# A change to a kernel

A Trainium2 kernel in raw Bass. Each change is traced through the code before it is run; then its result is given, and at the end why.

## The inputs

From the reference program:

~~~python
D_MODEL = 1024
BATCH = 1
SEQ = 256
DEPTH = 2
BRANCH_WIDTH = 512
N_BRANCHES = 3
HEAD_DIM = 64
NSA_HEADS = BRANCH_WIDTH // HEAD_DIM
NSA_KV_GROUPS = 2
NSA_GROUP = NSA_HEADS // NSA_KV_GROUPS
NSA_WIDTH = NSA_HEADS * HEAD_DIM
CMP_LEN = 32
CMP_STRIDE = 16
SLC_BLOCK = 64
SLC_TOPN = 16
WINDOW = 512
CMP_HIDDEN = 256
Q_BLOCK = 128
CONV_WIDTH = BRANCH_WIDTH
CONV_K = 3
RET_HEADS = 4
RET_HEAD_DIM = BRANCH_WIDTH // RET_HEADS
RET_WIDTH = RET_HEADS * RET_HEAD_DIM
RET_CHUNK = 128
ROPE_BASE = 10000.0
D_FF = 3584
N_EXPERTS = 8
TOP_K = 2
N_DENSE = (DEPTH + 1) // 2
N_MOE = DEPTH // 2
LN_EPS = 1e-5
ALPHA = (2.0 * DEPTH) ** 0.25
BETA = (8.0 * DEPTH) ** -0.25
SPLIT_SIZES = (NSA_WIDTH, 6 * NSA_KV_GROUPS * HEAD_DIM, 3 * NSA_HEADS,
               CONV_WIDTH, CONV_WIDTH, CONV_WIDTH,
               RET_WIDTH, RET_WIDTH, RET_WIDTH, RET_WIDTH,
               N_BRANCHES * D_MODEL)
IN_COLS = sum(SPLIT_SIZES)
_drawn_inputs = setup_inputs
def setup_inputs(seed: int = 0) -> dict:
    key = jax.random.key(seed)
    ks = jax.random.split(key, 24)
    f32 = jnp.float32
    def nrm(k, shape, scale):
        return jax.random.normal(k, shape, f32) * scale
    L = DEPTH
    return {
        "x": nrm(ks[0], (BATCH, SEQ, D_MODEL), 1.0),
        "w_in": nrm(ks[1], (L, D_MODEL, IN_COLS), D_MODEL ** -0.5),
        "cmp_pos": nrm(ks[2], (L, 2, CMP_LEN, HEAD_DIM), 0.1),
        "cmp_w1": nrm(ks[3], (L, 2, CMP_LEN * HEAD_DIM, CMP_HIDDEN), (CMP_LEN * HEAD_DIM) ** -0.5),
        "cmp_b1": nrm(ks[4], (L, 2, CMP_HIDDEN), 0.01),
        "cmp_w2": nrm(ks[5], (L, 2, CMP_HIDDEN, HEAD_DIM), CMP_HIDDEN ** -0.5),
        "cmp_b2": nrm(ks[6], (L, 2, HEAD_DIM), 0.01),
        "conv_w": nrm(ks[7], (L, CONV_K, CONV_WIDTH), CONV_K ** -0.5),
        "ret_gn_g": 1.0 + nrm(ks[8], (L, RET_WIDTH), 0.01),
        "ret_gn_b": nrm(ks[9], (L, RET_WIDTH), 0.01),
        "w_br": nrm(ks[10], (L, N_BRANCHES, BRANCH_WIDTH, D_MODEL), BETA * BRANCH_WIDTH ** -0.5),
        "w_out": nrm(ks[11], (L, D_MODEL, D_MODEL), BETA * D_MODEL ** -0.5),
        "ln1_g": 1.0 + nrm(ks[12], (L, D_MODEL), 0.01),
        "ln1_b": nrm(ks[13], (L, D_MODEL), 0.01),
        "ln2_g": 1.0 + nrm(ks[14], (L, D_MODEL), 0.01),
        "ln2_b": nrm(ks[15], (L, D_MODEL), 0.01),
        "ffn_gate": nrm(ks[16], (N_DENSE, D_MODEL, D_FF), D_MODEL ** -0.5),
        "ffn_up": nrm(ks[17], (N_DENSE, D_MODEL, D_FF), D_MODEL ** -0.5),
        "ffn_down": nrm(ks[18], (N_DENSE, D_FF, D_MODEL), BETA * D_FF ** -0.5),
        "moe_router": nrm(ks[19], (N_MOE, D_MODEL, N_EXPERTS), D_MODEL ** -0.5),
        "moe_gate": nrm(ks[20], (N_MOE, N_EXPERTS, D_MODEL, D_FF), D_MODEL ** -0.5),
        "moe_up": nrm(ks[21], (N_MOE, N_EXPERTS, D_MODEL, D_FF), D_MODEL ** -0.5),
        "moe_down": nrm(ks[22], (N_MOE, N_EXPERTS, D_FF, D_MODEL), BETA * D_FF ** -0.5),
    }
def setup_inputs(seed=0):
    import zlib
    import numpy as np
    out = dict(_drawn_inputs(seed))
    spreads = {}
    factors = {'cmp_pos': 8.0,
     'cmp_b1': 41.564,
     'cmp_b2': 37.054,
     'ret_gn_g': 34.754,
     'ret_gn_b': 33.178,
     'ln1_g': 2.925,
     'ln2_g': 3.163,
     'ln2_b': 2.989,
     'ln1_b': 4.248}
    for name, (base, spread) in spreads.items():
        noise = np.random.default_rng([zlib.crc32(name.encode()), seed]).standard_normal(out[name].shape)
        drawn = base * np.exp(spread * noise) if base else spread * noise
        out[name] = __import__('jax').numpy.asarray(drawn.astype(out[name].dtype))
    for name, factor in factors.items():
        out[name] = (out[name] * factor).astype(out[name].dtype)
    return out
~~~

## The kernel

This version passes the check below. Parts that the changes do not touch are left out, as marked.

~~~python
from contextlib import ExitStack
import numpy as np
import concourse.bass as bass
from concourse import mybir
F32 = mybir.dt.float32
F32R = mybir.dt.float32r
BF16 = mybir.dt.bfloat16
I32 = mybir.dt.int32
U32 = mybir.dt.uint32
ALU = mybir.AluOpType
ACT = mybir.ActivationFunctionType
AX_X = mybir.AxisListType.X
P = 128
D = 1024
T = 256
TT = T // P
L = 2
DK = D // P
WB = 512
# ... lines 20 to 37 left out
SUB = 2048
MIX = 46
FFN = 6 * NB
LAYER = MIX + FFN
MOE0 = LAYER + MIX
RING = 3
RAW = 6
# ... lines 45 to 47 left out
SB = 2
TB = 4
YB = 6
# ... lines 51 to 53 left out
SCATTER = (YB, MB, TB, TB + 1)
# ... lines 55 to 65 left out
COMPRESS = (2, 4, 6, 8)
# ... lines 67 to 75 left out
C_W = C_FOLD + ZN
# ... lines 77 to 85 left out
class Chain:
    def __init__(self, eng, sem):
        self.eng, self.sem, self.n = eng, sem, 0
    def mark(self, ins):
        ins.then_inc(self.sem, 1)
        self.n = self.n + 1
    def wait(self):
        self.eng.wait_ge(self.sem, self.n)
# ... lines 94 to 96 left out
def trunk(nc, wstream, x, consts, constb, small, ln, router, out):
    with ExitStack() as ctx:
        def sb(name, shape, dt=F32):
            return ctx.enter_context(nc.sbuf_tensor(name, shape, dt))
        def sem(name):
            return ctx.enter_context(nc.semaphore(name))
        raw = sb("raw", [P, RAW, SUB])
        w_hi = sb("w_hi", [P, RING, SUB], F32R)
        w_lo = sb("w_lo", [P, RING, SUB], F32R)
        xT_hi = sb("xT_hi", [P, DK, T], F32R)
        xT_lo = sb("xT_lo", [P, DK, T], F32R)
        act_hi = sb("act_hi", [P, DK, T], F32R)
        act_lo = sb("act_lo", [P, DK, T], F32R)
        wr2 = sb("wr2", [P, DK, 2 * NE], F32R)
        X = sb("X", [P, TT, D])
        merged = sb("merged", [P, DK, T])
# ... lines 113 to 122 left out
        rv = sb("rv", [P, TT, WB])
        rg = sb("rg", [P, 4, T])
        G = sb("G", [P, 4, T])
        soft = sb("soft", [P, 2, D])
# ... lines 127 to 136 left out
        cst = sb("cst", [P, C_W])
# ... lines 138 to 140 left out
        stat = sb("stat", [P, 64])
# ... lines 142 to 152 left out
        x_rows = nc.dram_tensor("x_rows", (T, D), F32, kind="Internal").ap()
        eps = sb("eps", [P, 1])
        PS = ctx.enter_context(nc.psum_tensor("PS", [P, 8, 512], F32))
        ident = cst[:, C_ID:C_ID + P]
        decay = cst[:, C_DEC:C_DEC + RH * 256].rearrange("p (h c) -> p h c", h=RH)
        cosT = cst[:, C_COS:C_COS + T]
        sinT = cst[:, C_SIN:C_SIN + T]
        iota = cst[:, C_IOTA:C_IOTA + P]
        iota8 = cst[:, C_IOTA8:C_IOTA8 + NE]
        tri8 = cst[:, C_TRI8:C_TRI8 + NE * NE].rearrange("p (a b) -> p a b", a=NE)
        valid = cst[:, C_VALID:C_VALID + TT * NC].rearrange("p (t n) -> p t n", t=TT)
# ... lines 164 to 166 left out
        before = cb[:, B_LT:B_LT + P]
        ones = cb[:, B_ONE:B_ONE + P]
        token = cb[:, B_TOK:B_TOK + 2 * TT].rearrange("p (t n) -> p t n", t=TT)
        fold = cst[0:ZS, C_FOLD:C_FOLD + ZN]
        z = act_hi[:, :, :].rearrange("p a t -> p (a t)")[:, 0:12 * P].rearrange(
            "p (v r h g q) -> p h v g r q", h=2, v=2, g=3, r=8)
        zs = act_hi[:, :, :].rearrange("p a t -> p (a t)")[:, 0:12 * P].rearrange("p (v r c) -> p v r c", v=2, r=8)
        rqT, rkT = bufA, bufB[:, :, 2:T + 2]
        inn = kT[:, :, :, :].rearrange("p a g t -> p (a g t)")[:, 0:768].rearrange("p (b c) -> p b c", b=2)
        onorm = qT[:, :, :].rearrange("p a t -> p (a t)").rearrange("p (t c) -> p t c", t=TT)
        silu, hidden = bufA, bufB[:, :, 2:T + 2]
        silu_e = bufA[:, :, :].rearrange("p a t -> p (a t)")[:, 0:512]
# ... lines 179 to 185 stand in the diff
        acc = merged[:, :, :].rearrange("p a t -> p (a t)").rearrange("p (t d) -> p t d", t=TT)
        xe_hi = xT_hi[:, :, 0:P]
        xe_lo = xT_lo[:, :, 0:P]
        hT_hi = act_hi[:, :, :].rearrange("p a t -> p (a t)")[:, 0:512]
        hT_lo = act_lo[:, :, :].rearrange("p a t -> p (a t)")[:, 0:512]
        hL_hi = xT_hi[:, 0:4, P:2 * P]
        hL_lo = xT_lo[:, 0:4, P:2 * P]
        wr = bufA[:, 0, 0:DK * NE].rearrange("p (k c) -> p k c", k=DK)
        logits = PS[:, SB + 1:TB + 2:2, 0:2 * NE]
        landed = [sem(f"landed{i}") for i in range(RAW)]
        half_done, hi_done, lo_done = sem("half_done"), sem("hi_done"), sem("lo_done")
        part_hi, part_rdy, warm_rdy = sem("part_hi"), sem("part_rdy"), sem("warm_rdy")
        sub_used = sem("sub_used")
        half_unit = sem("half_unit")
        act_free, dve_free = sem("act_free"), sem("dve_free")
        const_in, lnp_in, wr_in, out_dma = (sem(n) for n in ("const_in", "lnp_in", "wr_in", "out_dma"))
        const_rdy = sem("const_rdy")
        id_in, pos_in = sem("id_in"), sem("pos_in")
        x_in = [sem(f"x_in{t}") for t in range(TT)]
# ... lines 205 to 210 stand in the diff
            sem(n) for n in ("s_ps", "max_rdy", "exp_rdy", "prob_rdy", "pt_ps", "ptA_rdy", "ptD_rdy", "av_ps",
                             "yA_hi", "yA_lo"))
        yB_hi, yB_lo = sem("yB_hi"), sem("yB_lo")
        rs_ps, inn_rdy, ra_ps, gvar_rdy, gstd_rdy, on_rdy, rt_ps, tanh_rdy, yC_rdy, yC_hi, yC_lo = (
            sem(n) for n in ("rs_ps", "inn_rdy", "ra_ps", "gvar_rdy", "gstd_rdy", "on_rdy",
                             "rt_ps", "tanh_rdy", "yC_rdy", "yC_hi", "yC_lo"))
        rot_rdy = sem("rot_rdy")
        m_rdy, m_hi, m_lo = sem("m_rdy"), sem("m_hi"), sem("m_lo")
        tok_ps, first_ps, half_ps = sem("tok_ps"), sem("first_ps"), sem("half_ps")
        var_rdy, std_rdy = sem("var_rdy"), sem("std_rdy")
        silu_rdy, hid_ff, hT_hi_rdy, hT_rdy = (sem(n) for n in ("silu_rdy", "hid_ff", "hT_hi_rdy", "hT_rdy"))
        wr_hi_rdy, wr_rdy, log_ps, cnt_in, cnt_ps, table_rdy, wts_rdy, pool_chain = (
            sem(n) for n in ("wr_hi_rdy", "wr_rdy", "log_ps", "cnt_in", "cnt_ps", "table_rdy", "wts_rdy", "pool_chain"))
        router_exp, router_exped = sem("router_exp"), sem("router_exped")
        pick_rdy, back_rdy, gather_ps, xe_hi_rdy, xe_rdy, bt_ps, bt_rdy = (
            sem(n) for n in ("pick_rdy", "back_rdy", "gather_ps", "xe_hi_rdy", "xe_rdy", "bt_ps", "bt_rdy"))
        rows_ps, rows_rdy, rows_out, rows_in = (sem(n) for n in ("rows_ps", "rows_rdy", "rows_out", "rows_in"))
        esilu_rdy, ehid_rdy, et_ps, ehT_hi, ehT_rdy, y_hi_rdy, y_rdy, scat_ps, acc_rdy = (
            sem(n) for n in ("esilu_rdy", "ehid_rdy", "et_ps", "ehT_hi", "ehT_rdy", "y_hi_rdy", "y_rdy", "scat_ps", "acc_rdy"))
        act_chain, dve_chain = sem("act_chain"), sem("dve_chain")
        block = ctx.enter_context(nc.Block())
        @block.sync
        def _(sp):
            sp.dma_start(ident, consts[:, C_ID:C_ID + P]).then_inc(id_in, 16)
            for t in range(TT):
                sp.dma_start(X[:, t, :], x[t * P:(t + 1) * P, :]).then_inc(x_in[t], 16)
            for c in range(2):
                at = slice(c * SUB // 2, (c + 1) * SUB // 2)
                sp.dma_start(raw[:, 0, at], wstream[0][:, at]).then_inc(landed[0] if c else part_in, 16)
            for t in range(1, RAW):
                sp.dma_start(raw[:, t], wstream[t]).then_inc(landed[t], 16)
                if t == 2:
                    sp.dma_start(sm[:, 0, 0:S_B1], small[0][:, 0:S_B1]).then_inc(pos_in, 16)
                if t == 3:
                    sp.dma_start(cst[:, P:C_W], consts[:, P:C_W]).then_inc(const_in, 16)
# ... lines 246 to 248 left out
            rest = NSUBS - RAW
            def load(slot, src, index):
                sp.wait_ge(lo_done, index - RAW + 1)
                sp.dma_start(raw[:, slot], src).then_inc(landed[slot], 16)
            with sp.Fori(0, rest // RAW) as i:
                for c in range(RAW):
                    t = i * RAW + (RAW + c)
                    load(c, wstream[bass.ds(t, 1)].rearrange("a p c -> (a p) c"), t)
            for t in range(RAW + rest // RAW * RAW, NSUBS):
                load(t % RAW, wstream[t], t)
            sp.wait_ge(table_rdy, 2)
            extra = sp.value_load(table[0:1, NX:NX + 1], min_val=0, max_val=NX)
            with sp.If(extra > 0):
                with sp.Fori(0, extra) as i:
                    e = sp.value_load(table[0:1, bass.ds(i, 1)], min_val=0, max_val=NE - 1)
                    with sp.Fori(0, FFN // RAW) as b:
                        for c in range(RAW):
                            t = e * FFN + b * RAW + (MOE0 + c)
                            load((NSUBS + c) % RAW, wstream[bass.ds(t, 1)].rearrange("a p c -> (a p) c"),
                                 i * FFN + b * RAW + (NSUBS + c))
            for c in range(2):
                load((NSUBS + c) % RAW, wstream[c], extra * FFN + (NSUBS + c))
        @block.tensor
        def _(pe):
# ... lines 273 to 275 left out
            def fm_first(bank, slot, n, ready):
                o = PS[:, bank, n * T:(n + 1) * T]
                for k in range(DK):
                    ready(k)
                    at = slice(k * 2 * P + n * P, k * 2 * P + (n + 1) * P)
# ... lines 281 to 283 left out
            def fm_first_low(o, slot, n, ready):
                for k in range(DK):
                    ready(k)
                    at = slice(k * 2 * P + n * P, k * 2 * P + (n + 1) * P)
                    last = mm(o, w_hi[:, slot, at], xT_lo[:, k, :], start=False, stop=(k == DK - 1))
                return last
            def first_unit(n, bank, slot, ready=None):
# ... lines 291 to 301 left out
                o = fm_first(bank, slot, 0, high_ready)
                fm_first_low(o, slot, 0, low_ready)
                return fm_first_low(fm_first(bank, slot, 1, both_ready), slot, 1, both_ready)
            def fm_unit(bank, slot, chunks, rhs_hi, rhs_lo, nk, cols, middle=None):
                for n, c in enumerate(chunks):
                    if n and middle:
                        middle()
                    o = PS[:, bank, n * T:(n + 1) * T]
# ... lines 310 to 386 left out
            def mixer(l):
# ... lines 388 to 409 left out
                def compress(s):
                    kv, half = divmod(COMPRESS.index(s), 2)
# ... lines 412 to 516 left out
                def ret_scores(h):
                    bank = SB + h % 2
# ... lines 519 to 523 left out
                    mm(PS[:, bank, T:T + P], rkT[:, h, P:T], rqT[:, h, P:T], start=True, stop=True).then_inc(rs_ps, 1)
# ... lines 525 to 541 left out
                def branch(s, b):
                    half = (s - BRANCH0 - 6 * b) // 5
# ... lines 544 to 576 left out
                for s in range(MIX):
# ... lines 578 to 602 left out
                    elif s < OUT0:
                        b, n = divmod(s - BRANCH0, 6)
# ... lines 605 to 610 left out
            def dense():
                f0 = MIX
                def up(b, s, which, first=False):
                    banks = (0, 1) if which == "gate" else (6, 7)
                    for n in range(2):
# ... lines 616 to 621 left out
                        fm_unit(banks[n], (static[0] + n) % RING, (0, 1), xT_hi, xT_lo, DK,
                                2 * P).then_inc(sub_used, 1)
                    static[0] += 2
                def down(b, s, first=False, final=False):
                    def lhs(k, t):
                        return act_hi[:, k, t * P:(t + 1) * P], act_lo[:, k, t * P:(t + 1) * P]
# ... lines 628 to 650 left out
            def router_high(t):
# ... lines 652 to 654 left out
                for k in range(DK):
                    mm(logits[:, t, :], xT_hi[:, k, t * P:(t + 1) * P], wr2[:, k, :], start=(k == 0), stop=False)
            def router_logits():
                router_high(1)
                for t in range(TT):
                    for k in range(DK):
                        if k % 4 == 0:
                            pe.wait_ge(xT_rdy, TT * 2 * 3 + 2 * t + k // 4 + 1)
                        last = mm(logits[:, t, :], xT_lo[:, k, t * P:(t + 1) * P], wr2[:, k, :], start=False,
                                  stop=(k == DK - 1))
# ... lines 665 to 667 left out
                m = [chosen_b[:, t, :] for t in range(TT)]
                mm(PS[:, 0, 0:NE], before, m[0], start=True, stop=True)
                mm(PS[:, 0, NE:2 * NE], before, m[1], start=True, stop=False)
                mm(PS[:, 0, NE:2 * NE], ones, m[0], start=False, stop=True)
# ... lines 672 to 686 stand in the diff
                    last = mm(PS[:, SB, 0:2], pick_b[:, t, :], token[:, t, :], start=(t == 0), stop=(t == TT - 1))
                last.then_inc(rows_ps, 1)
            def gathered(i):
                pe.wait_ge(rows_in, i * 16)
                for k in range(DK):
                    last = nc.tensor.transpose(PS[:, TB + k // 4, (k % 4) * P:(k % 4 + 1) * P],
                                               xg[:, k * P:(k + 1) * P], ident)
# ... lines 694 to 703 stand in the diff
                    return hT_hi[:, k * P:(k + 1) * P], hT_lo[:, k * P:(k + 1) * P]
                def lhs_last(k, t):
                    return hL_hi[:, k, :], hL_lo[:, k, :]
                def up_half(s, at, bank, n):
                    sub_ready(s)
                    tm_block([(bank, 0, 0)], at % RING, lhs_x, range(4 * n, 4 * n + 4), 512, n == 0,
                             n == 1).then_inc(sub_used, 1)
                def hidden_transposes(n):
                    pe.wait_ge(ehid_rdy, n + 1)
                    for c in range(4):
                        last = nc.tensor.transpose(PS[:, YB, c * P:(c + 1) * P], hidden_e[:, c * P:(c + 1) * P], ident)
# ... lines 715 to 742 left out
                def scatter(i):
                    pe.wait_ge(bt_rdy, i + 1)
                    for n in range(4):
                        c, t = divmod(n, 2)
                        if t == 0:
                            pe.wait_ge(y_rdy, i * 2 + (c + 1))
                        o, to, of = PS[:, SCATTER[n], :], backT[:, t * P:(t + 1) * P], slice(c * 512, (c + 1) * 512)
                        mm(o, to, y_hi[:, of], start=True, stop=False)
                        mm(o, to, y_lo[:, of], start=False, stop=True).then_inc(scat_ps, 1)
                with pe.Fori(0, n_items) as i:
                    s0 = i * FFN + MOE0
                    pe.wait_ge(xe_rdy, i * 2 + 1)
                    up_half(s0, MOE0, 0, 0)
                    pe.wait_ge(xe_rdy, i * 2 + 2)
                    up_half(s0 + 1, MOE0 + 1, 0, 1)
                    scatter(i)
                    up_half(s0 + 2, MOE0 + 2, 1, 0)
                    up_half(s0 + 3, MOE0 + 3, 1, 1)
                    body(i * NB, s0 + 4, MOE0 + 4, i)
                    with pe.Fori(1, NB - 2) as b:
                        body(i * NB + b, s0 + b * 6 + 4, MOE0 + 4)
                    body(i * NB + (NB - 2), s0 + (FFN - 8), MOE0 + 4, last=True)
                    gathered(i + 1)
                    down(i * NB + (NB - 1), s0 + (FFN - 2), MOE0 + 4, False, True, lhs_last)
                pe.wait_ge(xe_rdy, n_items * 2 + 2)
# ... lines 768 to 780 left out
        def _(act):
            activate = nc.scalar.activation
            chain = Chain(act, act_chain)
            def split(at, k=0):
                act.wait_ge(landed[at % RAW], (k + (at // RAW + 1)) * 16)
                if at >= RING:
                    act.wait_ge(sub_used, k * 6 + (at - RING + 1))
                src = raw[:, at % RAW]
                activate(w_hi[:, at % RING, 0:SUB // 2], src[:, 0:SUB // 2], ACT.Copy).then_inc(half_done, 1)
                activate(w_hi[:, at % RING, SUB // 2:SUB], src[:, SUB // 2:SUB], ACT.Copy).then_inc(hi_done, 1)
            def split_first():
                for c in range(4):
                    at = slice(c * SUB // 4, (c + 1) * SUB // 4)
                    if c % 2 == 0:
                        act.wait_ge(landed[0] if c else part_in, 16)
                    activate(w_hi[:, 0, at], raw[:, 0, at], ACT.Copy).then_inc(
                        (part_hi, part_hi, half_done, hi_done)[c], 1)
            def norm(n):
                if n == 3:
                    act.wait_ge(wr_in, 16)
                    activate(wr2[:, :, 0:NE], wr, ACT.Copy).then_inc(wr_hi_rdy, 1)
                for t in range(TT if n else 0):
                    act.wait_ge(var_rdy, TT * (n - 1) + t + 1)
# ... lines 804 to 814 stand in the diff
                activate(xT_hi[:, 4 * c:4 * c + 4, t * P:(t + 1) * P],
                         PS[:, NORM_BANKS[b], :].rearrange("p (k t) -> p k t", k=4), ACT.Copy).then_inc(xT_hi_rdy, 1)
            def load_norm(n):
                act.dma_start(lnp[:, :, :], ln[n - 1].partition_broadcast(P)).then_inc(lnp_in, 16)
            def mixer(l):
# ... lines 820 to 822 left out
                def after(s):
# ... lines 824 to 827 left out
                    if s == 0:
# ... lines 829 to 832 left out
                        for kv in range(2):
                            last = activate(z[:, 0, kv, 2].rearrange("p r q -> p q r"),
                                            sm[:, l, S_POS + kv * P:S_POS + (kv + 1) * P].rearrange(
                                                "p (q r) -> p q r", r=8), ACT.Copy)
                        last.then_inc(z_hi_rdy, 1)
                    act.wait_ge(sub_used, base + s + 1)
                    if s in (1, 3):
                        c = s - 1
                        activate(qT[:, c:c + 2], pa(HEAD[s]), ACT.Copy).then_inc(act_free, 1)
                    elif s == 0:
                        for g in range(NG):
                            for par in range(2):
                                activate(z[par * DH:(par + 1) * DH, 0, :, g].rearrange("p v r q -> p v q r"),
                                         pa(0)[g * DH:(g + 1) * DH, :, par::2].rearrange("p v (q r) -> p v q r", r=8),
                                         ACT.Copy).then_inc(z_hi_rdy, 1)
                    elif s == 5:
                        for g in range(NG):
                            for half in range(2):
                                last = activate(kT[half * DH:(half + 1) * DH, :, g, :], pa(3)[g * DH:(g + 1) * DH],
                                                ACT.Copy)
                        last.then_inc(act_free, 1)
                    elif s == 9:
                        activate(ngT[:, :], pa(5)[0:3 * NH, 0, :], ACT.Tanh, scale=0.5).then_inc(act_free, 1)
                    elif s == 8:
                        activate(hid[0:ZS, :], PS[0:ZS, YB, :], ACT.Copy).then_inc(hid_rdy, 1)
                    elif s in (10, 11):
                        c = 2 * (s - 10)
                        activate(bufA[:, c:c + 2], pa(s), ACT.Copy).then_inc(act_free, 1)
                    elif s == 15:
                        act.wait_ge(dve_free, unit_count(NU - 1, "dve") * l + unit_count(U_CONV_B + 1, "dve"))
                        activate(act_hi[:, 0:4], bufC[:, :, :], ACT.Copy).then_inc(yB_hi, 1)
                    elif s in (20, 21):
                        c = (s - 20) * T
                        activate(rv[:, :, c:c + T], pa(s), ACT.Copy).then_inc(act_free, 1)
                    elif s in (22, 23):
                        c = 2 * (s - 22)
                        activate(rg[:, c:c + 2], pa(s), ACT.Copy).then_inc(act_free, 1)
                    else:
                        b, n = divmod(s - BRANCH0, 6)
# ... lines 872 to 880 left out
                        activate(G[:, c:c + 2], pa(u), ACT.Tanh, scale=0.5).then_inc(act_free, 1)
                def merged_hi(half):
                    for n in range(2):
                        act.wait_ge(m_rdy, 4 * l + 2 * half + n + 1)
                        c = 4 * half + 2 * n
                        s = (c + 4) % DK
                        activate(act_hi[:, s:s + 2], merged[:, c:c + 2], ACT.Copy, scale=0.5).then_inc(m_hi, 1)
                def exps(j):
                    kind, qt, g, a = STEPS[j]
                    act.wait_ge(max_rdy, NS * l + j + 1)
                    if kind == "cmp":
                        activate(cprob[:, :, :], cprob[:, :, :], ACT.Exp, scale=DH ** -0.5).then_inc(exp_rdy, 1)
# ... lines 893 to 896 left out
                    for r in range(NR):
                        last = activate(prob[:, r, 0:w], PS[:, SB + r // 2, (r % 2) * T:(r % 2) * T + w], ACT.Exp,
                                        bias=stat[:, 8 + r:9 + r], scale=DH ** -0.5, accum_out=stat[:, 16 + r:17 + r])
                    last.then_inc(exp_rdy, 1)
                def drain_transposes(j):
                    kind, qt, g, a = STEPS[j]
                    act.wait_ge(pt_ps, NS * l + j + 1)
                    if kind == "cmp":
                        activate(cprobT[:, :], PS[:, TB, 0:2 * P], ACT.Copy).then_inc(ptA_rdy, 1)
                    else:
                        activate(probT[:, 0:512], PS[:, TB, :], ACT.Copy).then_inc(ptA_rdy, 1)
                def drain_group(j):
                    kind, qt, g, a = STEPS[j]
                    act.wait_ge(av_ps, 8 * l + sum(s[0] == "full" for s in STEPS[:j + 1]))
                    activate(act_hi[:, 4 + 2 * g:6 + 2 * g, qt * P:(qt + 1) * P],
                             PS[:, YB, 0:2 * P].rearrange("p (c t) -> p c t", c=2), ACT.Copy).then_inc(yA_hi, 1)
# ... lines 913 to 923 left out
                for s in range(MIX):
                    after(s)
                    if s < MIX - 2:
                        split(base + s + RING)
# ... lines 928 to 931 left out
                    if STEP0 - 1 <= s <= STEP0 + 2 * NS:
                        j, late = divmod(s + 1 - STEP0, 2)
# ... lines 934 to 940 left out
                    if s == STEP0 - 1:
                        act.wait_ge(vt_ps, l + 1)
                        activate(gate[:, :, :].rearrange("p t c -> p (t c)"), PS[:, TB, 0:TT * 24], ACT.Copy,
                                 bias=0.5, scale=0.5).then_inc(v_rdy, 1)
                    if s == RET0:
                        load_norm(2 * l + 1)
                    if s == RET0 + 1:
                        act.wait_ge(rs_ps, RH * (l + 1))
                        activate(rkT, rg[:, :, :], ACT.Tanh, scale=0.5).then_inc(tanh_rdy, 1)
                        act.wait_ge(gvar_rdy, l + 1)
                        activate(rstd[:, 0:8], mv[:, 0:8, 1], ACT.Sqrt, bias=eps[:, :]).then_inc(gstd_rdy, 1)
                    if s == RET0 + 3:
                        act.wait_ge(yC_rdy, l + 1)
                        activate(act_hi[:, 0:4], bufC[:, :, :], ACT.Copy).then_inc(yC_hi, 1)
            def dense():
# ... lines 956 to 962 left out
                def hidden_half(b, n):
                    act.wait_ge(hid_ff, b * 2 + (n + 1))
                    activate(act_hi[:, 2 * n:2 * n + 2], hidden[:, 2 * n:2 * n + 2], ACT.Copy).then_inc(hT_hi_rdy, 1)
                def body(b, k, at):
                    for c in range(6):
# ... lines 968 to 971 left out
                        split(at + c + RING, k)
                for n in range(2):
                    silu_half(0, f0 + n, n, True)
                    split(f0 + n + RING)
# ... lines 976 to 978 left out
                for c in range(2):
                    hidden_half(NB - 1, c)
                    split(f0 + FFN - 4 + c + RING)
            def experts():
                def gather(i):
                    for c in range(2):
                        act.wait_ge(gather_ps, i * 2 + (c + 1))
                        activate(xe_hi[:, 4 * c:4 * c + 4, :], PS[:, TB + c, :].rearrange("p (k t) -> p k t", k=4),
                                 ACT.Copy).then_inc(xe_hi_rdy, 1)
# ... lines 988 to 990 left out
                def hidden_block(n):
                    act.wait_ge(et_ps, n + 1)
                    activate(hT_hi, PS[:, YB, :], ACT.Copy).then_inc(ehT_hi, 1)
                def hidden_last(n):
                    act.wait_ge(et_ps, n + 1)
                    activate(hL_hi, PS[:, YB, :].rearrange("p (k t) -> p k t", k=4), ACT.Copy).then_inc(ehT_hi, 1)
                def body(n, k, s, item=None, last=False):
                    for c in range(6):
                        if c == 5 and last:
                            hidden_last(n + 1)
                        if c == 2:
                            act.wait_ge(ehid_rdy, n + 1)
                            silu_block(n + 1, s + 1)
                            if item is not None:
                                act.wait_ge(bt_ps, item + 1)
                                activate(backT, PS[:, MB, 0:T], ACT.Copy).then_inc(bt_rdy, 1)
                            hidden_block(n)
                        split(MOE0 + 6 + c, k)
# ... lines 1009 to 1014 stand in the diff
                    split(MOE0 + 2, i * NB)
                    split(MOE0 + 3, i * NB)
                    silu_block(i * NB, s0 + 1)
                    split(MOE0 + 4, i * NB)
                    split(MOE0 + 5, i * NB)
# ... lines 1020 to 1025 left out
                    split(MOE0 + 6, k)
                    gather(i + 1)
                    split(MOE0 + 7, k)
                    act.wait_ge(sub_used, s0 + FFN)
                    for c in range(2):
                        activate(y_hi[:, c * 512:(c + 1) * 512], PS[:, SB + c, :], ACT.Copy).then_inc(y_hi_rdy, 1)
            act.wait_ge(const_rdy, 1)
            activate(rstd[:, 0:1], eps[:, :], ACT.Copy)
            norm(0)
            split_first()
            for s in range(1, RING):
                split(s)
# ... lines 1038 to 1042 left out
            norm(2)
            mixer(1)
            norm(3)
            act.wait_ge(norm_rdy, 2 * TT * 3)
# ... lines 1047 to 1054 stand in the diff
            norm(4)
            act.wait_ge(norm_rdy, 2 * TT * 3 + 2)
            act.dma_start(out[0:P, :], X[:, 0, :]).then_inc(out_dma, 16)
            act.wait_ge(norm_rdy, 2 * TT * 3 + 3)
            act.dma_start(out[P:T, 0:512], X[:, 1, 0:512]).then_inc(out_dma, 16)
            act.wait_ge(norm_rdy, 2 * TT * 3 + 4)
            act.dma_start(out[P:T, 512:D], X[:, 1, 512:D]).then_inc(out_dma, 16)
            act.wait_ge(out_dma, 16 * 3)
        @block.gpsimd
        def _(pool):
# ... lines 1065 to 1089 left out
            for t in range(TT):
                for n, of in enumerate((past, wgt)):
                    last = g.tensor_tensor(chosen[n][t], sel, of[:, t, :].unsqueeze(1).broadcast_to([P, NX, NE]),
# ... lines 1093 to 1107 left out
                                             bounds_check=T - 1, oob_is_err=False).then_inc(rows_in, 16)
            pool.wait_ge(rows_in, 16 * NI)
        @block.vector
        def _(dve):
# ... lines 1112 to 1121 stand in the diff
            def first_part(c):
                at = slice(c * SUB // 4, (c + 1) * SUB // 4)
                if c < 2:
                    dve.wait_ge(part_hi, c + 1)
                else:
                    dve.wait_ge(half_done if c == 2 else hi_done, 1)
                v.tensor_tensor(w_lo[:, 0, at], raw[:, 0, at], w_hi[:, 0, at], ALU.subtract).then_inc(part_rdy, 1)
# ... lines 1129 to 1131 left out
            def add_x(n, t, c):
                o = X[:, t, c * 512:(c + 1) * 512]
                return v.scalar_tensor_tensor(o, o, ALPHA, PS[:, SB + 2 * t + c, :], ALU.mult, ALU.add)
            def stats(n, t, c):
                src = X if n < 4 else acc
                return v.bn_stats(bst[:, 2 * t + c, :], src[:, t, c * 512:(c + 1) * 512])
            def norm_tokens(n, t):
# ... lines 1139 to 1159 left out
                scale_and_shift(X, t)
            def aggregate(t):
                v.bn_aggr(mv[:, t, :], bst[:, 2 * t:2 * t + 2, :].rearrange("p a b -> p (a b)")).then_inc(var_rdy, 1)
            def scale_and_shift(src, t):
                cs = [slice(c * 512, (c + 1) * 512) for c in range(2)]
                for c in cs:
                    last = v.scalar_tensor_tensor(X[:, t, c], src[:, t, c], mv[:, t, 0:1], lnp[:, 0, c],
                                                  ALU.subtract, ALU.mult)
                chain.link(last)
                for c in cs:
                    v.scalar_tensor_tensor(X[:, t, c], X[:, t, c], rstd[:, t:t + 1], lnp[:, 1, c], ALU.mult,
                                           ALU.add).then_inc(norm_rdy, 1)
            def norm(n):
                if n == 3:
                    dve.wait_ge(wr_hi_rdy, 1)
                    v.tensor_tensor(wr2[:, :, NE:2 * NE], wr, wr2[:, :, 0:NE], ALU.subtract).then_inc(wr_rdy, 1)
                for t in range(TT if n else 0):
                    norm_tokens(n, t)
                if n < 4:
                    for b in range(4):
                        t, c = divmod(b, 2)
                        dve.wait_ge(xT_hi_rdy, 4 * n + b + 1)
                        at = (slice(None), slice(4 * c, 4 * c + 4), slice(t * P, (t + 1) * P))
                        v.tensor_tensor(xT_lo[at], PS[:, NORM_BANKS[b], :].rearrange("p (k t) -> p k t", k=4),
                                        xT_hi[at], ALU.subtract).then_inc(xT_rdy, 1)
# ... lines 1185 to 1187 left out
                    if n:
                        for t in range(2 if n < 3 else 0):
                            split(NEXT[n] - 2 + t + RING)
            def mixer(l):
# ... lines 1192 to 1225 left out
                def after(s, ms=(0, 1)):
# ... lines 1227 to 1266 left out
                    elif s in (14, 15):
# ... lines 1268 to 1270 left out
                        if s == 15:
                            dve.wait_ge(yB_hi, l + 1)
                            v.tensor_tensor(act_lo[:, 0:4], bufC[:, :, :], act_hi[:, 0:4],
                                            ALU.subtract).then_inc(yB_lo, 1)
# ... lines 1275 to 1278 left out
                    elif BRANCH0 <= s < OUT0:
# ... lines 1280 to 1282 left out
                        half = n // 5
                        for m in ms:
                            u = U_BR + 8 * b + 2 + 4 * half + m
                            if m == 0:
                                dve.wait_ge(half_unit, 6 * l + 2 * b + half + 1)
# ... lines 1288 to 1291 left out
                        if b == LAST_BRANCH:
                            for m in range(2):
                                c = 4 * half + 2 * m
                                q = (c + 4) % DK
                                dve.wait_ge(m_hi, 4 * l + 2 * half + m + 1)
                                v.scalar_tensor_tensor(act_lo[:, q:q + 2], merged[:, c:c + 2], 0.5,
                                                       act_hi[:, q:q + 2], ALU.mult, ALU.subtract).then_inc(m_lo, 1)
                def maxima(j):
                    kind, qt, g, a = STEPS[j]
                    dve.wait_ge(s_ps, NS * l + j + 1)
                    if kind == "cmp":
# ... lines 1303 to 1306 left out
                        v.tensor_tensor(cprob[:, :, :].rearrange("p (b i) n -> p b i n", b=2), s,
                                        top.unsqueeze(3).broadcast_to([P, 2, NH // 2, NC]),
                                        ALU.subtract).then_inc(max_rdy, 1)
# ... lines 1310 to 1342 left out
                def drain_transposes(j):
# ... lines 1344 to 1347 left out
                    v.tensor_copy(probT[:, 512:1024], PS[:, TB + 1, :]).then_inc(ptD_rdy, 1)
                def drain_group(j):
# ... lines 1350 to 1352 left out
                    v.tensor_tensor(act_lo[at], PS[:, YB, 0:2 * P].rearrange("p (c t) -> p c t", c=2), act_hi[at],
                                    ALU.subtract).then_inc(yA_lo, 1)
# ... lines 1355 to 1362 left out
                def group_norm():
# ... lines 1364 to 1373 left out
                    for n in range(8):
                        last = v.tensor_scalar(onorm[:, n // RH, (n % RH) * P:(n % RH + 1) * P], o[n], mv[:, n, 0:1],
                                               rstd[:, n:n + 1], ALU.subtract, ALU.mult)
# ... lines 1377 to 1386 left out
                def retained_lower():
                    dve.wait_ge(yC_hi, l + 1)
                    v.tensor_tensor(act_lo[:, 0:4], bufC[:, :, :], act_hi[:, 0:4], ALU.subtract).then_inc(yC_lo, 1)
                for s in range(MIX):
# ... lines 1391 to 1399 left out
                    if s == 10:
# ... lines 1401 to 1403 left out
                        for n in range(4):
                            own = slice(32 * n, 32 * n + NC)
                            last = v.tensor_copy(Vc[own, n, :], PS[own, MB, 64 + n // 2 * DH:64 + (n // 2 + 1) * DH])
                        last.then_inc(kc_rdy, 1)
                    j, late = divmod(s + 1 - STEP0, 2)
# ... lines 1409 to 1413 left out
                    if s < MIX - 2:
                        split(base + s + RING)
# ... lines 1416 to 1436 left out
            def dense():
                f0 = MIX
                def hidden_half(b, s, n):
# ... lines 1440 to 1444 left out
                    v.tensor_tensor(act_lo[:, 2 * n:2 * n + 2], hidden[:, 2 * n:2 * n + 2], act_hi[:, 2 * n:2 * n + 2],
                                    ALU.subtract).then_inc(hT_rdy, 1)
                def body(b, k, at):
                    for c in range(6):
                        if c < 2:
                            hidden_half(b, k * 6 + (at + c), c)
                        split(at + c + RING, k)
                split(f0 + RING)
                split(f0 + 1 + RING)
# ... lines 1454 to 1456 left out
                for c in range(2):
                    hidden_half(NB - 1, f0 + FFN - 4 + c, c)
                    split(f0 + FFN - 4 + c + RING)
            def routing():
                def at(a, n, k):
                    return route[:, a:a + n * k].rearrange("p (n k) -> p n k", n=n)
                lg, mx, ix, m1, m2, ch = (at(16 * n, TT, NE) for n in range(6))
# ... lines 1464 to 1469 stand in the diff
                    last = v.max(mx[:, t, :], lg[:, t, :])
                link(last)
                for t in range(TT):
                    last = v.max_index(idx8[:, t, :], mx[:, t, :], lg[:, t, :])
# ... lines 1474 to 1488 left out
                picks_first()
                v.tensor_tensor(route[:, 98:100], mx[:, :, 1], mx[:, :, 0], ALU.subtract).then_inc(router_exp, 1)
                link(v.tensor_scalar(over, PS[:, 0, 2 * NE:3 * NE], float(P), None, ALU.is_gt))
                link(v.reduce_sum(count, over, AX_X))
# ... lines 1493 to 1500 stand in the diff
                link(v.reciprocal(p1, s))
                link(v.tensor_tensor(p2, e, p1, ALU.mult))
                w1, w2 = at(112, TT, NE), at(128, TT, NE)
                v.tensor_tensor(w1, m1, wide(p1.unsqueeze(2)), ALU.mult)
# ... lines 1505 to 1510 stand in the diff
                last.then_inc(pick_rdy, 1)
            def picks(i):
                for t in range(TT):
                    last = v.tensor_scalar(pick_b[:, t, :], iota, slots[:, t, bass.ds(i, 1)], None, ALU.is_equal)
# ... lines 1515 to 1518 left out
            def gather(i):
                for c in range(2):
                    dve.wait_ge(xe_hi_rdy, i * 2 + (c + 1))
                    v.tensor_tensor(xe_lo[:, 4 * c:4 * c + 4, :], PS[:, TB + c, :].rearrange("p (k t) -> p k t", k=4),
                                    xe_hi[:, 4 * c:4 * c + 4, :], ALU.subtract).then_inc(xe_rdy, 1)
            def experts():
# ... lines 1525 to 1529 left out
                def lower(n):
                    dve.wait_ge(ehT_hi, n + 1)
                    v.tensor_tensor(hT_lo, PS[:, YB, :], hT_hi, ALU.subtract).then_inc(ehT_rdy, 1)
                def lower_last(n):
                    dve.wait_ge(ehT_hi, n + 1)
                    v.tensor_tensor(hL_lo, PS[:, YB, :].rearrange("p (k t) -> p k t", k=4), hL_hi,
                                    ALU.subtract).then_inc(ehT_rdy, 1)
                def body(n, k, s, item=None, last=False):
                    for c in range(6):
# ... lines 1539 to 1548 left out
                        split(MOE0 + 6 + c, k)
                def add_scattered(i, ns):
                    for n in ns:
                        c, t = divmod(n, 2)
# ... lines 1553 to 1558 left out
                def lower_y(i):
                    for c in range(2):
                        dve.wait_ge(y_hi_rdy, i * 2 + (c + 1))
                        of = slice(c * 512, (c + 1) * 512)
                        v.tensor_tensor(y_lo[:, of], PS[:, SB + c, :], y_hi[:, of], ALU.subtract).then_inc(y_rdy, 1)
                with dve.Fori(0, n_items) as i:
                    s0 = i * FFN + MOE0
# ... lines 1566 to 1568 left out
                    dve.wait_ge(gather_ps, i * 2 + 2)
                    picks(i + 1)
                    split(MOE0 + 2, i * NB)
                    split(MOE0 + 3, i * NB)
                    split(MOE0 + 4, i * NB)
                    add_scattered(i, (0, 1))
                    split(MOE0 + 5, i * NB)
# ... lines 1576 to 1579 left out
                    k = i * NB + (NB - 2)
                    body(k, k, s0 + (FFN - 8), last=True)
                    k = i * NB + (NB - 1)
                    split(MOE0 + 6, k)
# ... lines 1584 to 1590 stand in the diff
                for c in range(2):
                    last = stats(4, 0, c)
                add_scattered(n_items, (3,))
                chain.link(last)
# ... lines 1595 to 1614 left out
            split(1)
            split(2)
# ... lines 1617 to 1625 left out
def host_layout(a):
# ... lines 1627 to 1633 left out
    for l in range(L):
        w = a["w_in"][l]
        q, kv, ng, rest = w[:, :512], w[:, 512:1280], w[:, 1280:1304], w[:, 1304:]
        kv = kv.reshape(D, 3, 2, NG * DH)
        kv = np.concatenate([kv[:, 0].reshape(D, -1), kv[:, 1:, 0].reshape(D, -1), kv[:, 1:, 1].reshape(D, -1)], 1)
        ngp = np.zeros((D, 256), np.float32)
        ngp[:, :24] = ng
        conv_b, conv_c, conv_h = rest[:, :512], rest[:, 512:1024], rest[:, 1024:1536]
        ret, mg = rest[:, 1536:3584], rest[:, 3584:].reshape(D, 3, D)
        first = list(cut(np.concatenate([q, kv, ngp], 1), DK))
# ... lines 1644 to 1650 left out
        subs += list(cut(np.concatenate([conv_c, conv_h, conv_b, ret], 1), DK))
        for b in (1, 0, 2):
            g = cut(mg[:, b], DK)
            br = [rows(a["w_br"][l, b][:, c * 512:(c + 1) * 512], 4).reshape(P, SUB) for c in range(2)]
            subs += [g[0], g[1], br[0], g[2], g[3], br[1]]
        for c in range(2):
            wo = rows(a["w_out"][l][:, c * 512:(c + 1) * 512], DK)
            subs += [wo[:, 4 * h:4 * h + 4].reshape(P, SUB) for h in range(2)]
        if l == 0:
            gate, up, down = a["ffn_gate"][0], a["ffn_up"][0], a["ffn_down"][0]
            g, u = cut(gate, DK), cut(up, DK)
            d = down.reshape(2 * NB, 2, P, D).transpose(0, 2, 1, 3).reshape(2 * NB, P, SUB)
# ... lines 1663 to 1668 left out
    assert len(subs) == MOE0
    stream = np.empty((NSUBS, P, SUB), np.float32)
    stream[:MOE0] = subs
    t = MOE0
    def wide(w):
        return rows(w, DK).reshape(P, 2, DK // 2, NB, 512).transpose(3, 1, 0, 2, 4).reshape(NB, 2, P, SUB)
    for e in range(NE):
        g, u = wide(a["moe_gate"][0, e]), wide(a["moe_up"][0, e])
        d = a["moe_down"][0, e].reshape(NB, 2, 2, P, D).transpose(0, 1, 3, 2, 4).reshape(NB, 2, P, SUB)
# ... lines 1678 to 1711 left out
        at = C_DEC + 256 * h
# ... lines 1713 to 1751 left out
~~~

## The check

Each version is built for the chip and then run in the instruction-level simulator with its race detector on. The run must end, and the outputs must be finite and agree with the reference within bounds. A version can fail by a data race, a semaphore race, a deadlock, NaN or inf, wrong values, a read of memory that it has not written, or a refusal by the build. The simulator fills memory that was never written with NaN and refuses most reads of bytes that still belong to an earlier tile.

## Change 1, to the kernel above

~~~diff
--- before.py
+++ after.py
@@ -179,7 +179,9 @@
         hidden_e = tmp[:, :, :].rearrange("p a t -> p (a t)")
         y_hi = act_hi[:, :, :].rearrange("p a t -> p (a t)")[:, 512:512 + D]
         y_lo = act_lo[:, :, :].rearrange("p a t -> p (a t)")[:, 512:512 + D]
-        pick = rv[:, 0, 0:TT * P].rearrange("p (t s) -> p t s", t=TT)
+        pick = xT_lo[:, 0:TT, P:2 * P]
+        X_hi, X_lo = (a[:, :, :].rearrange("p a t -> p (a t)").rearrange("p (t d) -> p t d", t=TT)
+                      for a in (act_hi, act_lo))
         xg = G[:, :, :].rearrange("p a t -> p (a t)")
         back = rv[:, 0, TT * P:2 * TT * P].rearrange("p (t s) -> p t s", t=TT)
         backT = act_hi[:, :, :].rearrange("p a t -> p (a t)")[:, 512 + D:512 + D + T]
@@ -205,6 +207,7 @@
         part_in = sem("part_in")
         norm_rdy, norm_ps, xT_hi_rdy, xT_rdy = (sem(n) for n in ("norm_rdy", "norm_ps", "xT_hi_rdy", "xT_rdy"))
         z_hi_rdy, vt_ps, v_rdy = sem("z_hi_rdy"), sem("vt_ps"), sem("v_rdy")
+        Xh_rdy, Xl_rdy, low_ps = sem("Xh_rdy"), sem("Xl_rdy"), sem("low_ps")
         hid_rdy, ht_ps, hbias_rdy, hidT_rdy, w2_ps, kc_rdy = (
             sem(n) for n in ("hid_rdy", "ht_ps", "hbias_rdy", "hidT_rdy", "w2_ps", "kc_rdy"))
         s_ps, max_rdy, exp_rdy, prob_rdy, pt_ps, ptA_rdy, ptD_rdy, av_ps, yA_hi, yA_lo = (
@@ -672,15 +675,19 @@
                 mm(PS[:, 0, 2 * NE:3 * NE], ones, m[0], start=True, stop=False)
                 mm(PS[:, 0, 2 * NE:3 * NE], ones, m[1], start=False, stop=True).then_inc(cnt_ps, 1)
                 stay_busy(3)
-            def gather_first(half):
-                if half == 0:
+            def gather_first(low):
+                of, bank, done = (X_lo, YB, low_ps) if low else (X_hi, TB, gather_ps)
+                if low:
+                    pe.wait_ge(Xl_rdy, 2 * TT)
+                else:
+                    pe.wait_ge(Xh_rdy, 2 * TT)
                     pe.wait_ge(pick_rdy, 1)
-                for k in range(4 * half, 4 * half + 4):
+                for k in range(DK):
                     for t in range(TT):
-                        last = mm(PS[:, TB + k // 4, (k % 4) * P:(k % 4 + 1) * P], X[:, t, k * P:(k + 1) * P],
+                        last = mm(PS[:, bank + k // 4, (k % 4) * P:(k % 4 + 1) * P], of[:, t, k * P:(k + 1) * P],
                                   pick[:, t, :], start=(t == 0), stop=(t == TT - 1))
                     if k % 4 == 3:
-                        last.then_inc(gather_ps, 1)
+                        last.then_inc(done, 1)
             def row_numbers(i):
                 pe.wait_ge(pick_rdy, i + 1)
                 for t in range(TT):
@@ -694,10 +701,10 @@
                     if k % 4 == 3:
                         last.then_inc(gather_ps, 1)
             def experts():
-                gather_first(0)
+                gather_first(False)
                 pe.wait_ge(table_rdy, 1)
                 n_items = pe.value_load(table[0:1, NX + 1:NX + 2], min_val=NE, max_val=NI)
-                gather_first(1)
+                gather_first(True)
                 def lhs_x(k, t):
                     return xe_hi[:, k, :], xe_lo[:, k, :]
                 def lhs_h(k, t):
@@ -804,11 +811,20 @@
                     activate(rstd[:, t:t + 1], mv[:, t, 1:2], ACT.Sqrt, bias=eps[:, :]).then_inc(std_rdy, 1)
                     if n < 3 or (n == 3 and t == 0):
                         split(NEXT[n] - 2 + t + RING)
-                    if n == 3:
-                        high(n, 2 * t)
-                        high(n, 2 * t + 1)
+                    if n == 3 and t == 0:
+                        high(n, 0)
+                        high(n, 1)
+                    if n == 3 and t == 1:
+                        whole(0)
+                        high(n, 2)
+                        high(n, 3)
+                        whole(1)
                 for b in range(4 if n < 3 else 0):
                     high(n, b)
+            def whole(t):
+                for c in range(2):
+                    at = slice(c * 512, (c + 1) * 512)
+                    activate(X_hi[:, t, at], X[:, t, at], ACT.Copy).then_inc(Xh_rdy, 1)
             def high(n, b):
                 act.wait_ge(norm_ps, 4 * n + b + 1)
                 t, c = divmod(b, 2)
@@ -1009,6 +1025,7 @@
                 gather(0)
                 act.wait_ge(table_rdy, 1)
                 n_items = act.value_load(table[0:1, NX + 1:NX + 2], min_val=NE, max_val=NI)
+                act.wait_ge(Xl_rdy, 2 * TT)
                 activate(backT, cst[:, 0:T], ACT.Copy, scale=0.0).then_inc(bt_rdy, 1)
                 with act.Fori(0, n_items) as i:
                     s0 = i * FFN + MOE0
@@ -1047,8 +1064,6 @@
             act.dma_start(x_rows.rearrange("(t p) d -> p t d", p=P), X[:, :, :]).then_inc(rows_out, 16)
             load_norm(4)
             activate(acc, X[:, :, :], ACT.Copy, scale=ALPHA).then_inc(acc_rdy, 1)
-            activate(y_hi, cst[:, 0:D], ACT.Copy, scale=0.0).then_inc(y_hi_rdy, 2)
-            activate(y_lo, cst[:, 0:D], ACT.Copy, scale=0.0).then_inc(y_rdy, 2)
             act.wait_ge(router_exp, 1)
             activate(route[:, 96:98], route[:, 98:100], ACT.Exp).then_inc(router_exped, 1)
             experts()
@@ -1112,10 +1127,15 @@
             v = nc.vector
             chain = Chain(dve, dve_chain)
             def split(at, k=0):
+                split_first_half(at, k)
+                split_second_half(at, k)
+            def split_first_half(at, k=0):
                 src = raw[:, at % RAW]
                 dve.wait_ge(half_done, k * 6 + (at + 1))
                 v.tensor_tensor(w_lo[:, at % RING, 0:SUB // 2], src[:, 0:SUB // 2], w_hi[:, at % RING, 0:SUB // 2],
                                 ALU.subtract)
+            def split_second_half(at, k=0):
+                src = raw[:, at % RAW]
                 dve.wait_ge(hi_done, k * 6 + (at + 1))
                 v.tensor_tensor(w_lo[:, at % RING, SUB // 2:SUB], src[:, SUB // 2:SUB],
                                 w_hi[:, at % RING, SUB // 2:SUB], ALU.subtract).then_inc(lo_done, 1)
@@ -1464,6 +1484,8 @@
                 link = chain.link
                 v.memset(wts[:, :, 0], 0.0)
                 link(v.memset(slots[:, :, NI], -1.0))
+                for n in range(3):
+                    lower_whole(n)
                 dve.wait_ge(log_ps, 1)
                 link(v.reduce_sum(lg, logits.rearrange("p t (h e) -> p t e h", h=2), AX_X))
                 for t in range(TT):
@@ -1493,8 +1515,11 @@
                 v.tensor_copy(table[0:1, NX:NX + 1], count[0:1, :])
                 v.tensor_scalar(table[0:1, NX + 1:NX + 2], count[0:1, :], float(NE), None,
                                 ALU.add).then_inc(table_rdy, 1)
-                split(MOE0 + 1)
-                gather(0)
+                lower_whole(3)
+                split_first_half(MOE0 + 1)
+                gather_first()
+                split_second_half(MOE0 + 1)
+                v.memset(stat[:, 0:1], 0.0).then_inc(y_rdy, 2)
                 dve.wait_ge(router_exped, 1)
                 e, s, p1, p2 = (route[:, a:a + 2] for a in (96, 100, 102, 104))
                 link(v.tensor_scalar(s, e, 1.0, None, ALU.add))
@@ -1505,6 +1530,17 @@
                 link(v.tensor_tensor(w2, m2, wide(p2.unsqueeze(2)), ALU.mult))
                 v.tensor_tensor(wgt, w1, w2, ALU.add).then_inc(wts_rdy, 1)
                 dve.wait_ge(table_rdy, 1)
+            def lower_whole(n):
+                t, c = divmod(n, 2)
+                at = slice(c * 512, (c + 1) * 512)
+                dve.wait_ge(Xh_rdy, n + 1)
+                v.tensor_tensor(X_lo[:, t, at], X[:, t, at], X_hi[:, t, at], ALU.subtract).then_inc(Xl_rdy, 1)
+            def gather_first():
+                for c in range(2):
+                    dve.wait_ge(low_ps, c + 1)
+                    dve.wait_ge(xe_hi_rdy, c + 1)
+                    v.tensor_copy(xe_lo[:, 4 * c:4 * c + 4, :], PS[:, YB + c, :].rearrange(
+                        "p (k t) -> p k t", k=4)).then_inc(xe_rdy, 1)
             def picks_first():
                 for t in range(TT):
                     last = v.tensor_scalar(pick[:, t, :], iota, slots[:, t, 0:1], None, ALU.is_equal)
@@ -1584,7 +1620,7 @@
                     gather(i + 1)
                     split(MOE0 + 7, k)
                     dve.wait_ge(table_rdy, 2)
-                    lower_y(i + 1)
+                    lower_y(i)
                 v.memset(stat[:, 0:1], 0.0).then_inc(rows_rdy, NX)
                 add_scattered(n_items, (0, 1, 2))
                 dve.wait_ge(acc_rdy, n_items * 4 + 4)
~~~

### Trace

1. Hunks in order.
- `pick` moves from `rv` to `xT_lo[:, 0:TT, P:2*P]`. `X_hi` and `X_lo` are views over all of `act_hi` and `act_lo`.
- Semaphores `Xh_rdy`, `Xl_rdy` and `low_ps` are new.
- PE `gather_first` now makes two passes: `X_hi` into banks 4 and 5, `X_lo` into banks 6 and 7.
- PE `experts` calls it with False, then True.
- ACT `norm(3)` gains `whole(0)` and `whole(1)`.
- ACT `experts` waits `Xl_rdy` before `backT`.
- The ACT zeroing of `y_hi` and `y_lo` goes, with its increments of 2.
- DVE `split` is cut into halves, `lower_whole` and `gather_first` are added, a `stat` memset increments `y_rdy` by 2, and `lower_y(i+1)` becomes `lower_y(i)`.

2. Shapes. `act_hi` is [128, 8, 256], so 2048 per partition, and `X_hi` is [128, 2, 1024]: equal. `whole(0)` covers flat 0:1024, `whole(1)` 1024:2048. In the gather, `of[:, t, k*P:(k+1)*P]` is [128, 128] F32R and `pick[:, t, :]` is [128, 128] F32R, where both operands were F32 before. The dtypes match and each output is 128 fp32 columns of one bank. Four groups per bank run one after another, each t=0 then t=1, so no `start` clears a group still open. No SBUF tensor is added.

3. Does `whole(0)` overwrite `act_hi` while the dense `down` still reads it? That read is `act_hi[:, k, t*P:(t+1)*P]` for both t. `whole(0)` sits under `t == 1`, after `act.wait_ge(var_rdy, TT*(n-1)+t+1)` = 6, that is, after both tokens' `aggregate`. Those statistics cover both halves of `X` after `add_x`, which reads the finished PSUM sums. The exact waits in `norm_tokens` are left out, but the sums cannot be used before the down matmuls end. Both views are therefore dead. DVE writes `X_lo` later still.

4. Is `X` finished when ACT copies it? `whole(0)` follows `high(3, 1)`, which waits `norm_ps` 14; those transposes read normalised `X[:, 0]`. `whole(1)` follows `high(3, 3)`, with `norm_ps` 16. The PE-side `norm_rdy` waits are left out, but the transposes have `X` as their source. DVE reads `X` in `lower_whole(n)` after `Xh_rdy` n+1, so its own write of `X` has been signalled through PE and ACT. This matters because the Trainium skill's VectorE page says a same-engine read after write is not made safe by the drain alone.

5. Can the norm order lock up? ACT at t=1 issues the Sqrt (`std_rdy`) before `whole(0)`, so DVE can finish t=1, PE can transpose, then come `high(3, 2)`, `high(3, 3)` and `whole(1)`. DVE's own norm loop needs `xT_hi_rdy` 13 to 16, all incremented before `whole(1)`. Then `lower_whole(0..2)` needs `Xh_rdy` 1, 2, 3. No ACT wait in this stretch depends on those subtractions. No cycle.

6. `pick` in `xT_lo[:, 0:2, 128:256]`: who else uses those bytes? `router_logits` reads them at t=1. `picks_first` runs after `dve.wait_ge(log_ps, 1)`, where both tokens' logits are reduced. `xe_lo` is columns 0:128, disjoint. `hL_lo` overlaps `pick`, but `lower_last` waits `ehT_hi`, fed by `et_ps` from transposes that PE issues after both gathers; matmuls complete in program order. Later trips use `pick_b`. The low pass finds `pick` intact.

7. First gather by hand. PE False: waits `Xh_rdy` 4 and `pick_rdy` 1, fills banks 4 and 5, `gather_ps` 1, 2. Bank 5 held logits, which DVE reduced before the picks. Next `table_rdy` 1, then True: `Xl_rdy` 4, banks 6 and 7, `low_ps` 1, 2. DVE issues the `table_rdy` increment, then `lower_whole(3)` (raising `Xl_rdy` to 4), then the first half of the split, then waits `low_ps` and `xe_hi_rdy`. ACT supplies `xe_hi_rdy` from `gather(0)` after `router_exp`, which DVE gave earlier. Nothing in this circle waits on `lo_done` of MOE0+1, held back by the second half. PE first needs that half at `up_half(s0+1, ...)`, after the gathers. No lock.

8. Banks 6 and 7: could an earlier reader still be there? PE's `router_logits` waited `xT_rdy` up to 12+2+1+1 = 16, so every norm bank was read, whichever they are. `stay_busy` is left out, but it is on PE and called before the gathers. DVE copies bank 6 while PE may fill bank 7, a different bank; ACT reads 4 and 5. The next writer of 6 and 7 is `scatter(0)`, issued after PE waits `xe_rdy` 2, which DVE's second `tensor_copy` increments. The reads are complete by then. The same wait covers ACT's reads of 4 and 5 through `xe_hi_rdy`.

9. Split halves: `split_first_half(MOE0+1)` waits `half_done`, the second waits `hi_done` and increments `lo_done` once. The second half redefines `src`. The first half's ordering on DVE's queue is as it stood, with only the copies between. Counts are unchanged.

10. `backT` is flat 1536:1792, inside `X_hi[:, 1, 512:768]`. Readers of those bytes: PE's high pass, closed by ACT's `gather(0)` waiting `gather_ps` 2; DVE's `lower_whole(3)`, closed by the new `act.wait_ge(Xl_rdy, 2 * TT)`. Without that wait it would race; it is present.

11. The removed zeroing: what does `scatter(0)` now multiply? `y_hi` is flat 512:1536 of `act_hi`, holding `X_hi`; `y_lo` holds `X_lo`. Both are written and finite, and PE has waited `Xh_rdy` 4 and `Xl_rdy` 4. `backT` is zero by `scale=0.0`, so the products are zero with no NaN. `hT_hi` and `hT_lo` are flat 0:512, outside.

12. Counts. `y_rdy`: the memset gives 2, and `scatter(0)` needs 1 and 2. Trip i ends with `lower_y(i)` giving 2 more: i=0 reaches 4, `scatter(1)` needs 3 and 4; the last scatter, at n_items, needs 2·n_items+2, which is reached. `y_hi_rdy` now starts at 0; ACT adds 2 per trip and `lower_y(i)` waits i*2+1, i*2+2. For i=0 that is 1, 2; for i=3 it is 7, 8. The removal and the index agree, and `y_rdy` is incremented by DVE alone. Old `lower_y(i+1)` would have hung; it is gone.

13. Can ACT's real `y_hi` or DVE's `y_lo` overwrite values `scatter(i)` still reads? ACT waits `sub_used` s0+FFN, raised by PE after that scatter; DVE follows through `y_hi_rdy`. Closed.

14. `xe_rdy` stays at two per gather, and `gather(i+1)` is untouched. `stat[:, 0:1]` is also memset at the end by the same engine; ACT's printed uses are columns 8 upward.

15. Values: `xe_hi` becomes the one-hot pick of already rounded `X_hi`, and re-rounding leaves it. `xe_lo` becomes the pick of the rounded remainder, the same pair that splitting the gathered row gave. Empty slots give zeros. The precision is kept.

16. Forecast: no fault found. The riskiest new access is ACT's `backT` write over `X_hi`, closed by `act.wait_ge(Xl_rdy, 2 * TT)` with `gather_ps` 2. Residual doubt lies in left-out lines such as `norm_tokens` and `stay_busy`. The version is expected to pass.

Verdict before the run: it passes the check (chance of passing: 86 in 100).

### Result

The version passed the check.

## Why change 1 passed

A near version failed with a data race:

~~~text
RaceCondition: Single-core race (core 0)
WRITE(act_hi) without proper synchronization with prior op READ(act_hi) which is DVE instruction #758, but this WRITE is only synchronized with DVE instructions through #757.
Prior Instruction I-9277 : DVE TensorTensor wait:S[Xh_rdy]>=4 out=[dt.float32r@act_lo_set+1536:[[2048, 128], [1, 512]]] in=[dt.float32@X_set+1536:[[2048, 128], [1, 512]], dt.float32r@act_hi_set+1536:[[2048, 128], [1, 512]]] op=AluOpType.subtract  update:S[Xl_rdy]++1
Current Instruction I-7459 : ACT Activation out=[dt.float32r@act_hi_set+1536:[[2048, 128], [1, 256]]] in=[dt.float32@cst_set:[[2053, 128], [1, 256]], 0, 0, 0] func=ActivationFunctionType.Copy  update:S[bt_rdy]++1
~~~

From that version to this one:

~~~diff
--- before.py
+++ after.py
@@ -1026,4 +1026,5 @@
                 act.wait_ge(table_rdy, 1)
                 n_items = act.value_load(table[0:1, NX + 1:NX + 2], min_val=NE, max_val=NI)
+                act.wait_ge(Xl_rdy, 2 * TT)
                 activate(backT, cst[:, 0:T], ACT.Copy, scale=0.0).then_inc(bt_rdy, 1)
                 with act.Fori(0, n_items) as i:
~~~

The easiest place to break is the overlap between `backT` and `X_hi`. `backT` is `act_hi` flat 1536:1792, which is `X_hi[:, 1, 512:768]`. `lower_whole(3)` (t=1, c=1) reads `X_hi[:, 1, 512:1024]`, flat 1536:2048, on DVE, while ACT zeroes `backT` in `experts`.

ACT's other waits do not cover that read. `gather(0)` waits `gather_ps`, which covers PE's high pass but not that DVE read. `act.wait_ge(table_rdy, 1)` meets a DVE increment issued directly before `lower_whole(3)`.

The near version lacks only `act.wait_ge(Xl_rdy, 2 * TT)`. Its message names the pair: DVE I-9277, the subtract reading `act_hi_set+1536`, and ACT I-7459, the Copy writing the same start with `bt_rdy`. The write is ordered with DVE through #757, but the read is #758. That #757 is likely the `table_rdy` instruction.

The subtract itself raises `Xl_rdy` to 4, so the wait orders the write after the read. The deciding rule is that a write after another engine's read of the same bytes needs a semaphore. The message enforces it, and the Trainium skill says the engines synchronise only through semaphores.

The removed zeroing is also balanced: `v.memset(stat[:, 0:1], 0.0).then_inc(y_rdy, 2)` keeps the `y_rdy` count, and `lower_y(i)` matches `y_hi_rdy` now starting at 0.

On a chip. No chip run of this version is shown, and a pass in the simulator leaves that open.

The trace in hindsight. Step 10 decided it: it named the `backT` overlap and the wait that closes it, and the near version's message confirms both.

Step 3 is false in "while the dense `down` still reads it". ACT runs `mixer(1)` directly before `norm(3)`, so the last readers come from that mixer; its `merged_hi` fills `act_hi`. The wait quoted there, `var_rdy` 6, recounts correctly.

Steps 3 and 4 leaned on the left-out `norm_tokens` and transposes. Step 8 leaned on the left-out `stay_busy` and on `MB` being bank 7, which is not printed. The last `scatter` call, used in step 12, is also left out. The pass settles these doubts for the checker. The other recounts hold: `norm_ps` 14 and 16, `xT_rdy` 16, `y_rdy` 2·n_items+2.

To carry over. When a change puts a new view over a buffer that a later write reuses, list every engine that reads the view and check that the writer waits, directly or through other engines, on a semaphore raised by the last read itself or by a later compute instruction or drain of that engine, not by an instruction issued just before it.
